# A change to a kernel

A Trainium2 kernel in Tile. Each change is traced through the code before it is run; then its result is given, and at the end why.

## The inputs

From the reference program:

~~~python
D_MODEL = 1024
BATCH = 1
SEQ = 128
DEPTH = 2
DEC_BATCH = 1
DEC_SEQ = 1024
PAST_LEN = 128
GRID_W = 64
EPS = 1e-6
D_CONV = 512
CONV_K = 31
NA_HEADS = 8
HEAD_DIM = 64
D_ATT = NA_HEADS * HEAD_DIM
NA_ROWS = 8
NA_COLS = 16
NA_QCB = 16
NA_KCB = NA_QCB + NA_COLS
ATT_SCALE = HEAD_DIM ** -0.5
Q_BLOCK = 128
D_IN_EVEN = 3 * D_CONV + 4 * D_ATT
SPLITS_EVEN = (D_CONV, 2 * D_CONV, 3 * D_CONV, 3 * D_CONV + D_ATT, 3 * D_CONV + 2 * D_ATT, 3 * D_CONV + 3 * D_ATT)
D_POOL = D_MODEL
POOL_WINDOWS = (2, 4, 8, 16)
POOL_GROUPS = 4
POOL_GD = D_POOL // POOL_GROUPS
kernel_name = 'hybrid_conv_natten_pool_diffusion_step'
_drawn_inputs = setup_inputs
def setup_inputs(seed: int = 0) -> dict:
    key = jax.random.key(seed)
    ks = jax.random.split(key, 32)
    def nrm(k, shape, s):
        return jax.random.normal(k, shape, jnp.float32) * s
    d = D_MODEL
    return {
        'x_prompt': nrm(ks[0], (BATCH, SEQ, d), 1.0),
        'x_sample': nrm(ks[1], (DEC_BATCH, DEC_SEQ, d), 1.0),
        'cache_k_0': nrm(ks[2], (DEC_BATCH, PAST_LEN, NA_HEADS, HEAD_DIM), 1.0),
        'cache_v_0': nrm(ks[3], (DEC_BATCH, PAST_LEN, NA_HEADS, HEAD_DIM), 1.0),
        'c': nrm(ks[4], (DEC_BATCH, d), 1.0),
        'c_ctx': nrm(ks[5], (d,), 1.0),
        'norm_g_0': 1.0 + nrm(ks[6], (d,), 0.02),
        'w_ada_0': nrm(ks[7], (d, 3 * d), 0.5 * d ** -0.5),
        'b_ada_0': nrm(ks[8], (3 * d,), 0.02),
        'w_in_0': nrm(ks[9], (d, D_IN_EVEN), d ** -0.5),
        'conv_w_0': nrm(ks[10], (CONV_K, D_CONV), CONV_K ** -0.5),
        'conv_b_0': nrm(ks[11], (D_CONV,), 0.01),
        'conv_ln_g_0': 1.0 + nrm(ks[12], (D_CONV,), 0.02),
        'conv_ln_b_0': nrm(ks[13], (D_CONV,), 0.01),
        'q_norm_0': 1.0 + nrm(ks[14], (HEAD_DIM,), 0.02),
        'k_norm_0': 1.0 + nrm(ks[15], (HEAD_DIM,), 0.02),
        'rpb_0': nrm(ks[16], (NA_HEADS, 2 * NA_ROWS - 1, 2 * NA_COLS - 1), 0.1),
        'w_out_0': nrm(ks[17], (D_CONV + D_ATT, d), (D_CONV + D_ATT) ** -0.5),
        'norm_g_1': 1.0 + nrm(ks[18], (d,), 0.02),
        'w_ada_1': nrm(ks[19], (d, 3 * d), 0.5 * d ** -0.5),
        'b_ada_1': nrm(ks[20], (3 * d,), 0.02),
        'w_in_1': nrm(ks[21], (d, 2 * D_POOL), d ** -0.5),
        'pool_w_1': nrm(ks[22], (POOL_GROUPS, POOL_GD, POOL_GD), POOL_GD ** -0.5),
        'pool_scale_1': 1.0 + nrm(ks[23], (D_POOL,), 0.02),
        'w_out_1': nrm(ks[24], (D_POOL, d), D_POOL ** -0.5),
    }
def setup_inputs(seed=0):
    import zlib
    import numpy as np
    out = dict(_drawn_inputs(seed))
    spreads = {}
    factors = {'cache_k_0': 7.048,
     'cache_v_0': 5.5,
     'norm_g_0': 2.836,
     'conv_b_0': 8.0,
     'conv_ln_g_0': 8.0,
     'conv_ln_b_0': 38.186,
     'q_norm_0': 8.0,
     'k_norm_0': 3.024,
     'rpb_0': 200.0,
     'norm_g_1': 8.0,
     'b_ada_1': 4.28,
     'pool_scale_1': 68.002}
    for name, (base, spread) in spreads.items():
        noise = np.random.default_rng([zlib.crc32(name.encode()), seed]).standard_normal(out[name].shape)
        drawn = base * np.exp(spread * noise) if base else spread * noise
        out[name] = jnp.asarray(drawn.astype(out[name].dtype))
    for name, factor in factors.items():
        out[name] = (out[name] * factor).astype(out[name].dtype)
    return out
~~~

## The kernel

This version passes the check below. Parts that the changes do not touch are left out, as marked.

~~~python
from collections import deque
from contextlib import ExitStack
import numpy as np
import concourse.bass as bass
import concourse.tile as tile
from concourse import mybir
from concourse.masks import make_identity
F32 = mybir.dt.float32
F32R = mybir.dt.float32r
AF = mybir.ActivationFunctionType
ALU = mybir.AluOpType
AX = mybir.AxisListType
P = 128
EPS = 1e-6
NEG = -1e30
D = 1024
G = 384
SLOT = 1536
WUNIT = 1024
V_C, V_CC, V_NG, V_BA, V_CB, V_LG, V_LB, V_PS, V_QN, V_KN = 0, 8, (16, 48), (24, 56), 80, 84, 88, 92, 100, 101
# ... lines 21 to 24 left out
def body(tc, A, O):
    nc = tc.nc
    with ExitStack() as ctx:
        const = ctx.enter_context(tc.tile_pool(name="const", bufs=1))
        wp = ctx.enter_context(tc.tile_pool(name="wp", bufs=2))
# ... lines 30 to 34 left out
def _body(tc, nc, A, O, const, wp, arena, tmpp, smp, psp):
    ve, se, gp, te, sy = nc.vector, nc.scalar, nc.gpsimd, nc.tensor, nc.sync
# ... lines 37 to 40 left out
    def slot(i, dtype=F32, name="s"):
        return arena.tile([P, SLOT], dtype, tag=f"S{i}", bufs=1, name=nm(name))
    def bank(tag):
        return psp.tile([P, 512], F32, tag=tag, bufs={"mm": 4, "tp": 2, "cv": 2}[tag], name=nm(tag))
# ... lines 45 to 54 left out
    def f(ap):
        return ap.bitcast(F32)
# ... lines 57 to 69 left out
    for r0, src, n in (
        (V_C, A["c"][0], 8), (V_CC, A["c_ctx"], 8), (V_NG[0], A["norm_g_0"], 8), (V_BA[0], A["b_ada_0"], 24),
    ):
        (se if r0 == V_CC else sy).dma_start(rows[r0 : r0 + n, :P], src.rearrange("(r p) -> r p", p=P))
    XS = (12, 13, 14, 15, 17, 19, 20, 12, 13)
    def x_src(t):
        return A["x_prompt"][0] if t == 8 else A["x_sample"][0, t * P : (t + 1) * P, :]
# ... lines 77 to 80 left out
    def rstd_of(ss, n, scale, width=1):
# ... lines 82 to 93 left out
        se.activation(slot(18, name="junk")[:, :D], xt[t], AF.Square, accum_out=ss)
# ... lines 95 to 100 left out
    V = const.tile([P, NV], F32, name="V")
# ... lines 102 to 109 left out
    ve.tensor_scalar(sc.rearrange("p k c -> p c k"), cu.rearrange("p (c k) -> p c k", c=2), 0.5, None, ALU.mult)
    vq = const.tile([P, 12], F32, name="vq")
    qn8, lgh, lbh = vq[:, 0:1], vq[:, 1:5], vq[:, 5:9]
    kn = V[:, V_KN : V_KN + 1]
# ... lines 114 to 116 left out
    late = [
        (rows2[r0 - NV0 : r0 - NV0 + n, :P], src.rearrange("(r p) -> r p", p=P))
        for r0, src, n in (
# ... lines 120 to 123 left out
    for r0, src in ((V_QN, A["q_norm_0"]), (V_KN, A["k_norm_0"])):
        late.append((
            rows2[r0 - NV0 : r0 - NV0 + 1, :P].rearrange("o (a d) -> o a d", a=2),
            src.unsqueeze(0).unsqueeze(0).broadcast_to([1, 2, 64]),
        ))
    late.append((knb, A["k_norm_0"].unsqueeze(0).broadcast_to([P, 64])))
    late.append((cwn[:31, :], A["conv_w_0"]))
    def late_vectors():
        ps = bank("tp")
        te.transpose(out=ps[:, : NV - NV0], in_=rows2[: NV - NV0, :P], identity=ident[: NV - NV0, : NV - NV0])
        ve.tensor_copy(V[:, NV0:], ps[:, : NV - NV0])
        ve.tensor_scalar(qn8, V[:, V_QN : V_QN + 1], 0.125, None, ALU.mult)
        ve.tensor_scalar(lgh, V[:, V_LG : V_LG + 4], 0.5, None, ALU.mult)
        ve.tensor_scalar(lbh, V[:, V_LB : V_LB + 4], 0.5, None, ALU.mult)
        ps = bank("tp")
        for c in range(4):
            te.transpose(out=ps[:, c * 32 : c * 32 + 31], in_=cwn[:31, c * P : (c + 1) * P], identity=ident[:31, :31])
        ve.tensor_scalar(convw[:, :, :31], ps[:, :P].rearrange("p (c k) -> p c k", c=4)[:, :, :31], 0.5, None, ALU.mult)
    def split(raw, n=WUNIT, c=256):
        hi = wp.tile([P, WUNIT], F32R, tag="whi", bufs=4, name=nm("whi"))
        lo = wp.tile([P, WUNIT], F32R, tag="wlo", bufs=4, name=nm("wlo"))
        se.copy(hi[:, :n], raw[:, :n])
        ve.tensor_tensor(lo[:, :n], raw[:, :n], f(hi[:, :n]), ALU.subtract)
        return hi.rearrange("p (k c) -> p k c", c=c), lo.rearrange("p (k c) -> p k c", c=c)
    W0_AT = {1: ((0, 0),), 2: ((0, 1), (1, 0)), 3: ((1, 1),)}
    def load_raw0(c, u):
        wi = A["w_in_0"]
        mem = slot((18, 20)[c], name="raw")[:, :WUNIT] if u else None
        return load_raw([wi[:, c * P : (c + 1) * P], wi[:, 512 + c * P : 512 + (c + 1) * P]], (4 * u,), mem)[0]
    def load_raw(srcs, at=None, mem=None):
        raws = []
        if srcs and srcs[0].shape[1] == 512:
            for k0 in range(0, srcs[0].shape[0] // P, 2):
                raw = wp.tile([P, WUNIT], F32, tag="raw", bufs=2, name=nm("raw"))
                sy.dma_start(raw.rearrange("p (k c) -> p k c", c=512), srcs[0][k0 * P : (k0 + 2) * P, :].rearrange("(k p) c -> p k c", p=P))
                raws.append((raw, WUNIT, 512))
            return raws
        nk = srcs[0].shape[0] // P if srcs else 0
        for k0 in at or range(0, nk, 4):
# ... lines 163 to 165 left out
            for s in srcs:
                w = s.shape[1]
                sy.dma_start(
# ... lines 169 to 172 left out
            raws.append((raw, n * 256))
# ... lines 174 to 188 left out
    def bg(ns):
        owed[0] += ns
        i = 0
        while owed[0] > 0 and i < len(streams):
            v = next(streams[i], 0)
# ... lines 194 to 200 left out
    def bg_until(cond):
        while streams and not cond():
            if next(streams[0], 0) == 0:
                del streams[0]
    def dma_later(dst, src):
        with tc.issue_after(last["x"]):
            last["d"] = sy.dma_start(dst, src)
    SH = [const.tile([P, 8, 2], F32, name=f"SH{l}") for l in range(2)]
    SC = [const.tile([P, 8, 2], F32, name=f"SC{l}") for l in range(2)]
    gsc = [tc.dram_tile([2, D], F32, name=f"gsc{l}") for l in range(2)]
    def fin_shift(l, dst, src, k0, n):
        b = V[:, V_BA[l] + k0 : V_BA[l] + k0 + n].unsqueeze(2).broadcast_to([P, n, 2])
        ve.tensor_tensor(dst[:, k0 : k0 + n, :], src, b, ALU.add)
    def fin_scale(l, dst, src, k0, n):
        b = V[:, V_BA[l] + 8 + k0 : V_BA[l] + 8 + k0 + n].unsqueeze(2).broadcast_to([P, n, 2])
        g = V[:, V_NG[l] + k0 : V_NG[l] + k0 + n].unsqueeze(2).broadcast_to([P, n, 2])
        ve.tensor_tensor(dst[:, k0 : k0 + n, :], src, b, ALU.add)
        ve.scalar_tensor_tensor(dst[:, k0 : k0 + n, :], dst[:, k0 : k0 + n, :], 1.0, g, ALU.add, ALU.mult)
    WAS = (0, 1, 2, 3, 4, 5, 6, 7, 8, 9, 10, 11, 16, 21, 22, 23)
    ads = [const.tile([P, P], F32, name=f"ads{i}") for i in range(2)]
    for t in ads:
        gp.memset(t, 0.0)
# ... lines 223 to 226 left out
    for m in range(4):
        for t in X_AT.get(m, ()):
            norm_x(t)
        for c, u in W0_AT.get(m, ()):
            first_w[c, u] = split(*load_raw0(c, u))
        for kh in range(2):
            for x in range(2):
                t = slot(WAS[4 * m + 2 * kh + x], name="wada")[:, :D].rearrange("p (k c) -> p k c", c=256)
                c0 = x * D + m * 256
                sy.dma_start(t, A["w_ada_0"][kh * 512 : (kh + 1) * 512, c0 : c0 + 256].rearrange("(k p) c -> p k c", p=P))
                wt[m, kh, x] = t
                if m and late:
                    sy.dma_start(*late.pop(0))
    def ada0(m):
        adp = bank("cv")
# ... lines 242 to 252 left out
        adt = bank("cv")
# ... lines 254 to 259 left out
    def ada_strips(l, col, n, fin):
        st = {}
        def step(k):
            w = slot(ADS[st_i[0] % len(ADS)], name="wad")[:, : 4 * n]
            st_i[0] += 1
            dma_later(w, A[f"w_ada_{l}"][k * P : (k + 1) * P, col : col + 4 * n])
            if k == 0:
                st["b"] = bank("tp")
            for q in range(4):
                r = 32 * q
                te.matmul(
                    st["b"][r : r + 2, :n], sc[:, k, :], w[:, q * n : (q + 1) * n],
                    start=(k == 0), stop=(k == 7), tile_position=(0, r),
                )
            if k == 7:
                fin(st["b"])
        for k in range(8):
            adq.append(lambda k=k: step(k))
    st_i = [0]
    def ada_steps(n=None):
        while adq and n != 0:
            adq.popleft()()
            n = None if n is None else n - 1
    def ada_cols(l, b, c0):
        t = tmp("adr")
        gp.memset(t[:98, :G], 0.0)
        for r in range(0, P, 32):
            ve.tensor_copy(t[r : r + 2, :G], b[r : r + 2, :G])
        o = bank("tp")
        for i in range(3):
            te.transpose(out=o[:, i * P : i * P + 98], in_=t[:98, i * P : (i + 1) * P], identity=ident[:98, :98])
        for q in range(4):
            i = 0
            while i < 3 and c0 + 3 * q + i < 16:
                c = c0 + 3 * q + i
                m = min(3 - i, 8 - c % 8)
                src = o[:, :G].rearrange("p (i x) -> p i x", i=3)[:, i : i + m, 32 * q : 32 * q + 2]
                if c < 8:
                    fin_shift(l, SH[l], src, c, m)
                else:
                    fin_scale(l, SC[l], src, c - 8, m)
                i += m
    def ada_gate(l, b, n, q0, a0):
        r, hb = tmp("gr"), tmp("gb")
        g0 = 0
        for q in range(q0, 4):
            a = a0 if q == q0 else 0
            p = slice(32 * q, 32 * q + 2)
            src = A[f"b_ada_{l}"][2 * D + g0 : 2 * D + g0 + n - a]
            sy.dma_start(hb[p, a:n], src.unsqueeze(0).broadcast_to([2, n - a]))
            ve.tensor_tensor(r[p, a:n], b[p, a:n], hb[p, a:n], ALU.add)
            ve.tensor_scalar(r[p, a:n], r[p, a:n], 0.5, None, ALU.mult)
            sy.dma_start(gsc[l][:, g0 : g0 + n - a], r[p, a:n])
            g0 += n - a
    def ada_rest():
# ... lines 315 to 317 left out
        ada_strips(0, 2 * D, 256, lambda b: ada_gate(0, b, 256, 0, 0))
        ada_strips(1, 0, G, lambda b: ada_cols(1, b, 0))
        ada_strips(1, 4 * G, G, fin11)
    def load_gates(l):
        gt = {}
        for c in range(2):
            for hf in range(2):
                gt[c, hf] = gtile(2 * c + hf)
                sy.dma_start(gt[c, hf], gsc[l][c : c + 1, hf * 512 : (hf + 1) * 512].broadcast_to([P, 512]))
        return gt
    def make_h(g, src, l, hs, then=None):
        for k in range(8):
            if then and k % 2 == 0:
                ada0(k // 2)
            b = bank("tp" if k % 2 == 0 or then else "cv")
            for i in range(3):
                te.transpose(out=b[:, i * P : (i + 1) * P], in_=src[i][:, k * P : (k + 1) * P], identity=ident)
            hi, lo = hsl(hs, 0, k, g), hsl(hs, 1, k, g)
            t = tmp("h")
            for a, e, c in ((0, G, 0),) if g < 2 else ((0, 256, 0), (256, G, 1)):
                s, o = SC[l][:, k, c : c + 1], SH[l][:, k, c : c + 1]
                se.activation(t[:, a:e], b[:, a:e], AF.Identity, bias=o, scale=s)
            ve.tensor_copy(hi, t[:, :G])
            (ve if k % 2 else gp).tensor_tensor(lo, t[:, :G], f(hi), ALU.subtract)
            if then:
                then(k)
    def hslots(ids):
        return [
            tuple(slot(i, F32R, "h").rearrange("p (k t) -> p k t", t=G) for i in ids[2 * kh : 2 * kh + 2]) for kh in range(2)
# ... lines 347 to 353 left out
    vs = tc.dram_tile([D, 512], F32, name="vscr")
    y0d = tc.dram_tile([9 * P, D], F32, name="y0scr")
# ... lines 356 to 359 left out
    zc, za, qkn = {}, {}, {}
    ut = {}
    def silu2(ps, out, n=G):
        th = tmp("th")
        se.activation(th[:, :n], ps, AF.Tanh, scale=0.5)
        ve.scalar_tensor_tensor(out, th[:, :n], 1.0, ps, ALU.add, ALU.mult)
    NPTS = (6, 14, 15, 15)
    ready, done, accs = {}, [], {}
    def pool_tap(c, g, k):
        u = ut[c]
        if g not in zc:
            zc[g] = slot(18 + g, name="zc").rearrange("p (k t) -> p k t", t=G)
        z = zc[g][:, c, :]
        w = convw[:, c, k : k + 1]
        pr = z if k == 0 else gr[:, 1200 + (k % 2) * 400 : 1200 + (k % 2) * 400 + G]
        for off, n, o in PIECES[g]:
            src = u[:, off + k : off + k + n]
            if k == 0:
                se.activation(pr[:, o : o + n], src, AF.Identity, bias=V[:, V_CB + c : V_CB + c + 1], scale=w)
            else:
                se.activation(pr[:, o : o + n], src, AF.Copy, scale=w)
        if k:
            gp.tensor_tensor(z, z, pr, ALU.add)
    def tap(c, g, k):
        u = ut[c]
        if k == NPTS[c]:
            accs[c, g] = bank("cv")
        z = zc[g][:, c, :]
        for off, n, o in PIECES[g]:
            src = u[:, off + k : off + k + n]
            acc = accs[c, g][:, o : o + n]
            zp = z[:, o : o + n]
            ve.scalar_tensor_tensor(
                zp if k == 30 else acc, src, convw[:, c, k : k + 1], zp if k == NPTS[c] else acc, ALU.mult, ALU.add
            )
    def conv_stream():
        seq = [(c, g) for c in range(4) for g in range(3)]
        ahead = 0
        for i, (c, g) in enumerate(seq):
            while ready.get(c, 0) < min(3, g + 2):
# ... lines 400 to 403 left out
            for k in range(NPTS[c], 31):
                tap(c, g, k)
                if i + 1 < len(seq) and ahead < NPTS[seq[i + 1][0]] and ready.get(seq[i + 1][0], 0) >= min(3, seq[i + 1][1] + 2):
# ... lines 407 to 409 left out
            if g == 2:
                done.append(c)
    normed = []
    def ln_stream():
        for g in range(3):
            for v in layer_norm(g):
                yield v
            normed.append(g)
    def layer_norm(g):
        st, bs = {}, []
        def stats_in(i):
            b = bank("tp")
            for c in range(4):
                te.transpose(out=b[:, c * P : (c + 1) * P], in_=zc[g][:, c, i * P : (i + 1) * P], identity=ident)
            bs.append(b)
        def stats(i):
            b = bs.pop(0)
# ... lines 427 to 431 left out
            ve.tensor_scalar(mr, mv[:, 0:1], r, -1.0, ALU.mult, ALU.mult)
            y = gtile(i)
            se.activation(y, b, AF.Identity, bias=mr, scale=r)
            st[i] = y
        def act_in(c):
            b = bank("tp")
            for i in range(3):
                te.transpose(out=b[:, i * P : (i + 1) * P], in_=st[i][:, c * P : (c + 1) * P], identity=ident)
            bs.append(b)
        def act(c):
            b = bs.pop(0)
            x2 = tmp("x2")
            se.activation(x2[:, :G], b[:, :G], AF.Identity, bias=lbh[:, c : c + 1], scale=lgh[:, c : c + 1])
            th = tmp("th")
            se.activation(th[:, :G], x2[:, :G], AF.Tanh)
            ve.scalar_tensor_tensor(zc[g][:, c, :], th[:, :G], 1.0, x2[:, :G], ALU.add, ALU.mult)
# ... lines 448 to 461 left out
    def p_ab(c):
        def glu(c, g, pa_, pb_):
            if g == 0:
                ut[c] = slot(US[c], name="u")[:, :UW] if c < 3 else gr[:, :UW]
                gp.memset(ut[c][:, 0:15], 0.0)
                gp.memset(ut[c][:, 1039:1054], 0.0)
                gp.memset(ut[c][:, 1182:1197], 0.0)
            th = tmp("th")
            se.activation(th[:, :G], pb_[:, :G], AF.Tanh, scale=0.5)
            for a, n, d in ((0, G, 15 + g * G),) if g < 2 else ((0, 256, 15 + 768), (256, P, 1054)):
                ve.scalar_tensor_tensor(ut[c][:, d : d + n], th[:, a : a + n], 1.0, pa_[:, a : a + n], ALU.add, ALU.mult)
            ready[c] = g + 1
        def fn(W):
            for g in range(3):
                if c == 0 and g == 0:
                    bs = [(units[x], bank("mm"), bank("mm")) for x in range(2)]
# ... lines 478 to 486 left out
                elif c != 1 or g:
                    pa_, pb_ = bank("mm"), bank("mm")
# ... lines 489 to 497 left out
    def p_v(vb):
        def fn(W):
            for t in range(0, 9, 2):
                b = bank("mm")
# ... lines 502 to 504 left out
                if t == 8:
                    se.copy(VP[:, vb * 256 : (vb + 1) * 256], b[:, :256])
                else:
                    s = tmp("vst")
                    se.copy(s, b)
                    se.dma_start(
# ... lines 511 to 515 left out
            if vb == 1:
                se.dma_start(O[3][0], VP.rearrange("p (h d) -> p h d", d=64))
# ... lines 518 to 520 left out
    def p_qk(pr):
        def fn(W):
# ... lines 523 to 526 left out
            for t in range(0, 9, 2):
                n = min(2, 9 - t)
                b = bank("mm")
# ... lines 530 to 532 left out
                se.activation(sq[:, : n * 256], b[:, : n * 256], AF.Square)
                ss = small(4 * n, "ssq")
                ve.tensor_reduce(ss, sq[:, : n * 256].rearrange("p (h d) -> p h d", d=64), AX.X, ALU.add)
                r = rstd_of(ss, 64, 1.0 / 64, 4 * n)
                for i in range(n):
                    tt = t + i
                    if (tt // 3, pr // 2) not in qkn:
                        qkn[tt // 3, pr // 2] = slot(12 + (tt // 3) * 2 + pr // 2, name="qk").rearrange("p (t c) -> p t c", c=512)
                    ve.tensor_tensor(
# ... lines 542 to 544 left out
                        ALU.mult,
                    )
                if t == 8:
                    s = tmp("kst")
                    gp.tensor_tensor(
# ... lines 550 to 552 left out
                        ALU.mult,
                    )
                    gp.dma_start(O[2][0, :, 2 * pr : 2 * pr + 2, :], s[:, :P].rearrange("p (h d) -> p h d", d=64))
                bg(3200)
        return fn
    def p_gb(blk):
        def fn(W):
            if blk == 0:
                bg_until(lambda: len(done) >= 3)
                streams.append(ln_stream())
            for s in range(2):
                for g in range(3):
                    if g not in za:
                        za[g] = slot(21 + g, name="za").rearrange("p (k t) -> p k t", t=G)
                    b = bank("mm")
                    chain_ws(b[:, :G], W, s * P, h0, g)
                    silu2(b[:, :G], za[g][:, 2 * blk + s, :])
                    bg(1500)
        return fn
    def p_ga(W0, W1):
        for g in range(3):
            for i in range(4):
                b = bank("mm")
                chain_ws(b[:, :G], (W0, W1)[i // 2], (i % 2) * P, h0, g)
                bg(1500)
                bg_until(lambda: len(normed) > g)
                t2 = tmp("t2")
# ... lines 580 to 589 stand in the diff
        t = slot(16, name="neg")
        gp.memset(t[:, :1440], NEG)
        dma_later(TB.rearrange("a b c d e -> (a b) (c d e)"), t[:, :1440])
        rp = A["rpb_0"]
        cs = 3 * 8 * 15 * 32
        def fill(jt, cq, n, w0, dw, i0, di):
            dst = bass.AP(TB.tensor, TB.offset + cq * cs + jt * 3840 + w0, [[32, 120], [cs + dw, n], [1, 16]])
            src = bass.AP(rp.tensor, rp.offset + i0, [[31, 120], [di, n], [1, 16]])
            sy.dma_start(dst, src)
        fill(0, 0, 8, 0, 0, 15, -1)
        fill(0, 8, 8, 0, 1, 7, 0)
        fill(1, 0, 16, 0, 1, 7, 0)
        fill(2, 0, 8, 8, 1, 7, 0)
        fill(2, 8, 8, 16, 0, 7, -1)
    EX = tc.dram_tile([8, 16, 3, 8, 256], F32, name="texp")
    def bias_windows():
        for m in range(8):
            sy.dma_start(
                EX[m].rearrange("q j h k -> (q j h) k"),
                TB[:, :, :, 7 - m : 15 - m, :].rearrange("q j h r w -> (q j h) (r w)"),
            )
    hold = {}
# ... lines 612 to 616 left out
    def bias_init(hf):
        for e in range(2):
            bias[hf, e] = slot(BS[hf][e], name="bias").rearrange("p (j k) -> p j k", k=512)
            win = bias[hf, e][:, :, 128:512] if hf == 0 else bias[hf, e][:, :, 0:384]
            cx = bias[hf, e][:, :, 0:128] if hf == 0 else bias[hf, e][:, :, 384:512]
            (gp if hf else ve).memset(win, NEG)
            (gp if hf else ve).memset(cx, 0.0)
    def bias_load(pr, hf):
        runs = ((0, 5), (5, 6), (6, 7), (7, 8)) if hf == 0 else ((0, 1), (1, 2), (2, 3), (3, 4), (4, 8))
        for e in range(2):
            h = 2 * pr + e
            for a, b in runs:
                off = 128 + RS[0][a] * 32 if hf == 0 else (RS[1][a] - 4) * 32
                m = 7 - DR0[hf][a]
                sy.dma_start(
# ... lines 632 to 644 left out
                dma_later(d[:, : 32 - rot, :], s[:, rot:, :])
                dma_later(d[:, 32 - rot :, :], s[:, :rot, :])
    def v_windows():
        for j in range(4):
            sy.dma_start(
                vwd[j, 0:4].rearrange("x (r w) c -> (x r) (w c)", r=4),
                vs.rearrange("(g w) c -> g w c", w=64)[:, CB[j] : CB[j] + 32, :].rearrange("g w c -> g (w c)"),
            )
    def v_load(pr):
        vw = {}
        for jj in range(2):
            x = VS[pr % 2][jj]
            t = (slot(x, name="vw") if x is not None else gr_tile())[:, :1280].rearrange("p (x c) -> p x c", c=P)
            sy.dma_start(t, vwd[2 * jj : 2 * jj + 2, :, :, pr * P : (pr + 1) * P].rearrange("j x m c -> m (j x) c"))
            for j in range(2):
                vw[2 * jj + j] = [t[:, 5 * j + x, :] for x in range(5)]
        return vw
    qkT = {}
    H = (slice(0, 64), slice(64, 128))
    def prep(pr):
        st = {}
# ... lines 666 to 698 stand in the diff
            se.copy(hv, cx)
# ... lines 700 to 709 stand in the diff
            g = a // G
            m = min(n, (g + 1) * G - a)
            out.append((za[g][:, c, a - g * G : a - g * G + m], m))
            a, n = a + m, n - m
        return out
    def scores(step):
        pr, hf, j0 = step
        qh, ql, kh, kl, _ = qkT[pr]
        o = 0 if hf == 0 else 512
        ps, sts = [], []
        def matmuls(i):
            j = j0 + i
            bs = [bank("mm"), bank("mm")]
            qo = slice(hf * 512 + j * P, hf * 512 + (j + 1) * P)
            for n, (q, k) in enumerate(((qh, kh), (qh, kl), (ql, kh))):
                for e in range(2):
                    kv = k[H[e], o : o + 1024].rearrange("p (r c) -> p r c", c=64)[:, :, CB[j] : CB[j] + 32]
                    te.matmul(bs[e].rearrange("p (r c) -> p r c", c=32), q[H[e], qo], kv, start=(n == 0), stop=(n == 2))
            ps.append(wp.tile([P, 2, 512], F32, tag="whi", bufs=4, name=nm("p")))
            sts.append(small(8, "st"))
            for e in range(2):
                ve.tensor_tensor_reduce(
                    out=ps[i][:, e, :], in0=bs[e], in1=bias[hf, e][:, JT[j], :], scale=-1.0, scalar=3e38, op0=ALU.add, op1=ALU.min,
                    accum_out=sts[i][:, e : e + 1],
                )
        def exp(i, e):
            p, st = ps[i][:, e, :], sts[i]
            se.activation(p, p, AF.Exp, bias=st[:, e : e + 1], scale=-1.0, accum_out=st[:, 2 + e : 3 + e])
        def norm(i):
            st = sts[i]
            ve.reciprocal(st[:, 4:6], st[:, 2:4])
            for e in range(2):
                gp.tensor_scalar(ps[i][:, e, :], ps[i][:, e, :], st[:, 4 + e : 5 + e], 0.0, ALU.mult, ALU.add)
        return matmuls, exp, norm, ps
    def turn(tb, p):
        for x in range(4):
            te.transpose(out=tb[:, x * P : (x + 1) * P], in_=p[:, x * P : (x + 1) * P], identity=ident)
    def values(step, pts, vw):
        pr, hf, j0 = step
        ob = bank("cv")
        order = (4, 0, 1, 2) if hf == 0 else (1, 2, 3, 4)
        for i in range(2):
            for n, x in enumerate(order):
                for e in range(2):
                    te.matmul(
                        ob[64 * e : 64 * e + 64, i * P : (i + 1) * P], vw[j0 + i][x][:, 64 * e : 64 * e + 64],
                        pts[i][:, e, n * P : (n + 1) * P], start=(n == 0), stop=(n == 3),
                    )
        def gate():
            r = 0
            for zp, m in za_tok(pr, hf * 512, 512):
                nr = m // 64
                zv = zp.rearrange("p (r c) -> p r c", c=64)[:, :, 16 * j0 : 16 * j0 + 32].rearrange("p r (j c) -> p r j c", j=2)
                ov = ob[:, : 2 * P].rearrange("p (j r c) -> p r j c", j=2, c=16)[:, r : r + nr, :, :]
                ve.tensor_tensor(zv, ov, zv, ALU.mult)
                r += nr
        return gate
    def prompt_attention(pr):
# ... lines 768 to 774 stand in the diff
            for e in range(2):
                ve.tensor_reduce(st[:, e : e + 1], bs[e][:, :P], AX.X, ALU.max)
# ... lines 777 to 801 stand in the diff
            bias_init(0)
# ... lines 803 to 809 stand in the diff
                hold["V"] = v_load(0)
    def first_scores():
        mm, ex, norm, ps = hold["S"] = scores(STEPS[0])
        for i in range(2):
            mm(i)
# ... lines 815 to 829 stand in the diff
        E = mybir.EngineType
        with tc.manual_schedule(engines={E.PE, E.Activation, E.DVE}):
            attention_steps()
# ... lines 833 to 863 stand in the diff
                gate()
            if s == n - 1:
# ... lines 866 to 900 stand in the diff
        hi = [slot(i, F32R, "wrh").rearrange("p (k c) -> p k c", c=512) for i in ids[:3]]
        lo = [slot(i, F32R, "wrl").rearrange("p (k c) -> p k c", c=512) for i in ids[3:]]
        rvs = []
        def load(k0):
            raw = wp.tile([P, WUNIT], F32, tag="raw", bufs=2, name=nm("raw"))
            rvs.append(raw.rearrange("p (k c) -> p k c", c=512))
            sy.dma_start(rvs[-1], A[f"w_out_{l}"][k0 * P : (k0 + 2) * P, 512:1024].rearrange("(k p) c -> p k c", p=P))
        for k0 in range(0, 2 * ahead, 2):
            load(k0)
        yield hi, lo
        for k0 in range(0, 8, 2):
            rv = rvs[k0 // 2]
            for k in (k0, k0 + 1):
                if k % 2 and l:
                    se.copy(hi[k // 3][:, k % 3, :], rv[:, k - k0, :])
                else:
                    gp.tensor_scalar(hi[k // 3][:, k % 3, :], rv[:, k - k0, :], 1.0, 0.0, ALU.mult, ALU.add)
                ve.tensor_tensor(lo[k // 3][:, k % 3, :], rv[:, k - k0, :], f(hi[k // 3][:, k % 3, :]), ALU.subtract)
            if k0 + 2 * ahead < 8:
                load(k0 + 2 * ahead)
            yield hi, lo
    def zsplit(zt, t, ids):
# ... lines 923 to 932 stand in the diff
            for i, (p, q) in enumerate(((0, 0), (0, 1), (1, 0))):
                te.matmul(b[:, c0 : c0 + n], zs[p][:, k, :], WL[k // 2][q][:, k % 2, c0 : c0 + n], start=(k == 0 and i == 0), stop=(k == 7 and i == 2))
        return b
    def out_right(zs, WR):
        b = bank("mm")
        for k in range(8):
            for i, (p, q) in enumerate(((0, 0), (0, 1), (1, 0))):
                te.matmul(b, zs[p][:, k, :], WR[q][k // 3][:, k % 3, :], start=(k == 0 and i == 0), stop=(k == 7 and i == 2))
        return b
    def add_gated(y, b, hf, gate):
        t = tmp("og")
        ve.tensor_tensor(t, b, gate, ALU.mult)
        yv = y[:, hf * 512 : (hf + 1) * 512]
# ... lines 946 to 968 stand in the diff
            s2 = small(2, "ss2")
            for hf in range(2):
                j = tmp("junk")
                se.activation(j, y[:, hf * 512 : (hf + 1) * 512], AF.Square, accum_out=s2[:, hf : hf + 1])
            ss = small(1, "ss")
            ve.tensor_tensor(ss, s2[:, 0:1], s2[:, 1:2], ALU.add)
            r = rstd_of(ss, D, 1.0 / D)
            ve.tensor_scalar(y, y, r, None, ALU.mult)
            xn.append(y)
            if t % 3 == 2:
                g = t // 3
                h1[g] = hslots(H1S[g])
                make_h(g, xn, 1, h1)
                xn = []
    def out1(WL, WR, gate, z1):
        pend = None
        for t in range(9):
            y = slot((17, 16, 0, 1)[t % 4], name="y")[:, :D]
            sy.dma_start(y, y0d[t * P : (t + 1) * P, :])
            zs = zsplit(z1, t, ((19, 22), (13, 15))[t % 2])
            c = 1 if t == 8 else 0
            if t < 8:
                add_gated(y, out_left(zs, WL), 0, gate[c, 0])
                add_gated(y, out_right(zs, WR), 1, gate[c, 1])
                gp.dma_start(O[1][0, t * P : (t + 1) * P, :], y)
            else:
                for a, n in ((512, 512), (0, 256), (256, 256)):
                    b = out_right(zs, WR) if a == 512 else out_left(zs, WL, a, n)
                    o = tmp("og")
                    yv = y[:, a : a + n]
                    ve.tensor_tensor(o[:, :n], b[:, a % 512 : a % 512 + n], gate[c, a // 512][:, a % 512 : a % 512 + n], ALU.mult)
                    ve.tensor_tensor(yv, yv, o[:, :n], ALU.add)
                    sy.dma_start(O[0][0, :, a : a + n], yv)
    Z1S = ((20, 4), (23, 5), (8, 9))
    UPS = (0, 1)
    DS = ((2, 3), (6, 7))
# ... lines 1005 to 1007 left out
    def p_u(gi_):
        def fn(W):
            w = 2 << gi_
            for s in range(2):
                u = slot(UPS[s], name="up")[:, :PUW]
                gp.memset(u[:, 0:PU0], 0.0)
                gp.memset(u[:, PU0 + 1024 : PU1], 0.0)
                gp.memset(u[:, PU1 + P : PUW], 0.0)
                for g in range(3):
                    b = bank("mm")
                    chain_ws(b[:, :G], W, s * P, h1, g)
                    if g < 2:
                        se.copy(u[:, PU0 + g * G : PU0 + (g + 1) * G], b[:, :G])
                    else:
                        se.copy(u[:, PU0 + 768 : PU0 + 1024], b[:, :256])
                        se.copy(u[:, PU1 : PU1 + P], b[:, 256:G])
                    bg(2500)
                hi, lo = (slot(i, F32R, "d")[:, : 3 * G] for i in DS[s])
                dd[s] = (hi, lo)
                streams.append(pool_stream(u, hi, lo, w))
        return fn
    def pool_stream(u, hi, lo, w):
        for seg in SEG:
            pool_seg(u, seg, hi, lo, w)
            yield 1000.0 + 500 * w.bit_length()
    def pool_seg(u, seg, hi, lo, w):
        g, x0, n, o, first, last = seg
        src, s0 = u, 0
        m = 1
        while m < w:
# ... lines 1038 to 1044 left out
            ve.tensor_tensor(t[:, :k], src[:, s0 + a0 : s0 + a0 + k], src[:, s0 + b0 : s0 + b0 + k], ALU.add)
            src, s0 = t, -lo_
            m *= 2
        sv = src[:, s0 + x0 : s0 + x0 + n]
        if first:
            e = sv[:, : w // 2]
            ve.tensor_tensor(e, e, corr[w][:, : w // 2], ALU.mult)
        if last and w > 2:
            e = sv[:, n - (w // 2 - 1) :]
            ve.tensor_tensor(e, e, corr[w][:, w // 2 : w - 1], ALU.mult)
        ve.scalar_tensor_tensor(sv, sv, 1.0 / w, u[:, x0 : x0 + n], ALU.mult, ALU.subtract)
        c0 = g * G + o
        se.copy(hi[:, c0 : c0 + n], sv)
        ve.tensor_tensor(lo[:, c0 : c0 + n], sv, f(hi[:, c0 : c0 + n]), ALU.subtract)
    def p_g(gi_):
        def fn(W):
            for s in range(2):
                k = 2 * gi_ + s
                for g in range(3):
                    if (g, k // 4) not in z1:
                        z1[g, k // 4] = slot(Z1S[g][k // 4], name="z1").rearrange("p (k t) -> p k t", t=G)
                    b = bank("mm")
# ... lines 1067 to 1070 left out
    def p_pool(gi_):
        def fn(W):
            bg_until(lambda: False)
            for s in range(2):
                k = 2 * gi_ + s
                for g in range(3):
                    b = bank("mm")
# ... lines 1078 to 1084 left out
                    zv = z1[g, k // 4][:, k % 4, :]
                    ve.scalar_tensor_tensor(zv, b[:, :G], V[:, V_PS + k : V_PS + k + 1], zv, ALU.mult, ALU.mult)
# ... lines 1087 to 1089 left out
    for c in range(4):
        items.append(([wi0[:, c * P : (c + 1) * P], wi0[:, 512 + c * P : 512 + (c + 1) * P]], p_ab(c)))
    for vb in range(2):
        items.append(([wi0[:, 2560 + vb * 256 : 2560 + (vb + 1) * 256]], p_v(vb)))
    for pr in range(4):
        items.append(([wi0[:, 1536 + pr * P : 1536 + (pr + 1) * P], wi0[:, 2048 + pr * P : 2048 + (pr + 1) * P]], p_qk(pr)))
    for blk in range(2):
        items.append(([wi0[:, 3072 + blk * 256 : 3072 + (blk + 1) * 256]], p_gb(blk)))
    def keep(key, then=None):
        def fn(W):
            hold[key] = W
# ... lines 1101 to 1103 left out
    items.append(([wi0[:, 1024:1280]], keep("GA")))
    items.append(([wi0[:, 1280:1536]], lambda W: p_ga(hold["GA"], W)))
    L0_AT = len(items) + 1
    items.append(([], lambda W: attention()))
    items.append(([A["w_out_0"][0:512, 0:512]], keep("L0")))
    def go_out0():
        out0(hold["L0"] + hold["L1"], hold["R"], hold["gate"])
    items.append(([A["w_out_0"][512:1024, 0:512]], keep("L1", go_out0)))
    for gi_ in range(4):
        items.append(([wi1[:, gi_ * 256 : (gi_ + 1) * 256]], p_u(gi_)))
        items.append(([wi1[:, 1024 + gi_ * 256 : 1024 + (gi_ + 1) * 256]], p_g(gi_)))
        items.append(([A["pool_w_1"][gi_]], p_pool(gi_)))
    items.append(([A["w_out_1"][0:512, 0:512]], keep("L0")))
    def go_out1():
        *_, WR = load_right(1, (10, 11, 12, 14, 18, 21))
        gate = load_gates(1)
        out1(hold["L0"] + hold["L1"], WR, gate, z1)
    items.append(([A["w_out_1"][512:1024, 0:512]], keep("L1", go_out1)))
    ada_rest()
    streams.append(conv_stream())
# ... lines 1124 to 1132 left out
    for i in range(len(items)):
        a, b = ahead.get(i, (1, 2))
# ... lines 1135 to 1147 left out
def kernel(**inputs):
# ... lines 1149 to 1157 left out
    for i, shape in enumerate(_OUTS):
        a_out.append(nc.dram_tensor(f"out_{i}", shape, mybir.dt.float32, kind="ExternalOutput").ap())
# ... lines 1160 to 1163 left out
~~~

## The check

Each version is built for the chip and then run in the instruction-level simulator with its race detector on. The run must end, and the outputs must be finite and agree with the reference within bounds. A version can fail by a data race, a semaphore race, a deadlock, NaN or inf, wrong values, a read of memory that it has not written, or a refusal by the build. The simulator fills memory that was never written with NaN and refuses most reads of bytes that still belong to an earlier tile. Tile gives a tile its slot at its first write; tiles of one tag take their slots in the order in which the code first writes them, while other ready work may be reordered; a deadlock over slots is found when the kernel is built.

## Change 1, to the kernel above

~~~diff
--- before.py
+++ after.py
@@ -580,10 +580,8 @@
                 silu2(b[:, :G], t2[:, :G])
                 z = zc[g][:, i, :]
                 ve.tensor_tensor(z, z, t2[:, :G], ALU.mult)
-                if g == 2 and i == 1:
+                if g == 2 and i == 2:
                     first_scores()
-                if g == 2 and i == 2:
-                    first_turned()
             attention_ahead(g)
     TB = tc.dram_tile([16, 3, 8, 15, 32], F32, name="tbias")
     def bias_table():
@@ -666,33 +664,31 @@
         def two_parts(b, hi, lo, sc_):
             se.activation(hi, b, AF.Copy, scale=sc_)
             return lambda: ve.scalar_tensor_tensor(lo, b, sc_, f(hi), ALU.mult, ALU.subtract)
-        def q_half(i):
+        def q_half(i, tag):
             if i == 0:
                 st["q"] = [slot(x, F32R, "q")[:, :D] for x in QS[pr % 2]]
-            b = bank("cv")
+            b = bank(tag)
             for t in range(4):
                 o = b.rearrange("p (j r c) -> p r j c", j=4, c=16)[:, 2 * t : 2 * t + 2, :, :]
                 te.transpose(out=o, in_=qk_at(4 * i + t, pr)[:, 0:P], identity=ident)
             o = slice(i * 512, (i + 1) * 512)
             return two_parts(b, st["q"][0][:, o], st["q"][1][:, o], qn8)
-        def k_half(i):
-            b = bank("cv")
+        def k_half(i, tag):
+            b = bank(tag)
             for t in range(4):
                 te.transpose(out=b[:, t * P : (t + 1) * P], in_=qk_at(4 * i + t, pr)[:, P : 2 * P], identity=ident)
             if i == 0:
                 st["k"] = [slot(x, F32R, "k") for x in KS[pr % 2]]
             o = slice(256 + i * 512, 768 + i * 512)
             return two_parts(b, st["k"][0][:, o], st["k"][1][:, o], kn)
-        def rest():
+        def rest(tag):
             qc = tmp("qc")
             ck = qc[:, 2 * P : 3 * P]
             last["ck"] = sy.dma_start(ck, A["cache_k_0"][0].rearrange("m h d -> m (h d)")[:, pr * P : (pr + 1) * P]).ins
-            b = bank("cv")
+            b = bank(tag)
             te.transpose(out=b[:, 0:P], in_=qk_at(8, pr)[:, 0:P], identity=ident)
             te.transpose(out=b[:, P : 2 * P], in_=qk_at(8, pr)[:, P : 2 * P], identity=ident)
             te.transpose(out=b[:, 2 * P : 3 * P], in_=ck, identity=ident)
-            se.activation(qc[:, 0:P], b[:, 0:P], AF.Copy, scale=qn8)
-            se.activation(qc[:, P : 2 * P], b[:, P : 2 * P], AF.Copy, scale=kn)
             cx = b[:, 2 * P : 3 * P].rearrange("p (r w) -> p r w", w=32).unsqueeze(2).broadcast_to([P, 4, 2, 32])
             kh, kl = st["k"]
             hv, lv = (x[:, 0:256].rearrange("p (r a w) -> p r a w", a=2, w=32) for x in (kh, kl))
@@ -700,10 +696,12 @@
             qkT[pr] = (*st["q"], kh, kl, qc[:, : 2 * P])
             def later():
                 ve.tensor_tensor(lv, cx, f(hv), ALU.subtract)
+                ve.tensor_scalar(qc[:, 0:P], b[:, 0:P], qn8, None, ALU.mult)
+                ve.tensor_scalar(qc[:, P : 2 * P], b[:, P : 2 * P], kn, None, ALU.mult)
                 for x in (kh, kl):
                     gp.tensor_scalar(x[:, 1280:1536], f(x[:, 0:256]), 1.0, 0.0, ALU.mult, ALU.add)
             return later
-        return [lambda: q_half(0), lambda: q_half(1), lambda: k_half(0), lambda: k_half(1), rest]
+        return [lambda x: q_half(0, x), lambda x: q_half(1, x), lambda x: k_half(0, x), lambda x: k_half(1, x), rest]
     def za_tok(c, a, n):
         out = []
         while n > 0:
@@ -768,7 +766,7 @@
         qp = qkT[pr][4]
         pp = tmp("pp")
         st = small(8, "st")
-        def first():
+        def first(tag):
             bs = [bank("cv"), bank("tp")]
             for e in range(2):
                 te.matmul(bs[e][:, :P], qp[64 * e : 64 * e + 64, :P], qp[64 * e : 64 * e + 64, P : 2 * P], start=True, stop=True)
@@ -777,25 +775,26 @@
             ve.tensor_scalar(st[:, 2:4], st[:, 0:2], -1.0, None, ALU.mult)
             for e in range(2):
                 se.activation(pp[:, e * P : (e + 1) * P], bs[e][:, :P], AF.Exp, bias=st[:, 2 + e : 3 + e], accum_out=st[:, 4 + e : 5 + e])
-        def second():
-            ve.reciprocal(st[:, 6:8], st[:, 4:6])
-            for e in range(2):
-                gp.tensor_scalar(pp[:, e * P : (e + 1) * P], pp[:, e * P : (e + 1) * P], st[:, 6 + e : 7 + e], 0.0, ALU.mult, ALU.add)
-        def third():
-            tb = bank("tp")
+            def later():
+                ve.reciprocal(st[:, 6:8], st[:, 4:6])
+                for e in range(2):
+                    gp.tensor_scalar(pp[:, e * P : (e + 1) * P], pp[:, e * P : (e + 1) * P], st[:, 6 + e : 7 + e], 0.0, ALU.mult, ALU.add)
+            return later
+        def second(tag):
+            tb = bank(tag)
             for e in range(2):
                 te.transpose(out=tb[:, e * P : (e + 1) * P], in_=pp[:, e * P : (e + 1) * P], identity=ident)
-            se.copy(pp[:, 2 * P : 4 * P], tb[:, : 2 * P])
-        def fourth():
-            ob = bank("cv")
+            return lambda: ve.tensor_copy(pp[:, 2 * P : 4 * P], tb[:, : 2 * P])
+        def third(tag):
+            ob = bank(tag)
             for e in range(2):
                 te.matmul(
                     ob[64 * e : 64 * e + 64, :P], VP[:, pr * P + 64 * e : pr * P + 64 * e + 64], pp[:, (2 + e) * P : (3 + e) * P],
                     start=True, stop=True,
                 )
             zv = za[2][:, pr, 256:384]
-            ve.tensor_tensor(zv, ob[:, :P], zv, ALU.mult)
-        return first, second, third, fourth
+            return lambda: ve.tensor_tensor(zv, ob[:, :P], zv, ALU.mult)
+        return first, second, third
     STEPS = [(pr, hf, j0) for pr in range(4) for hf in range(2) for j0 in (0, 2)]
     def attention_ahead(g):
         if g == 0:
@@ -803,7 +802,7 @@
             bias_load(0, 0)
         elif g == 1:
             for piece in prep(0):
-                piece()()
+                piece("cv")()
             bias_init(1)
             bias_load(0, 1)
             with tc.issue_after(last["ck"]):
@@ -815,15 +814,6 @@
             for e in range(2):
                 ex(i, e)
             norm(i)
-    def first_turned():
-        pt = hold["T"] = new_pt()
-        for x in range(4):
-            tb = bank(("tp", "cv")[x % 2])
-            turn(tb, hold["S"][3][x // 2][:, x % 2, :])
-            if x % 2:
-                ve.tensor_copy(pt[x // 2][:, x % 2, :], tb)
-            else:
-                se.copy(pt[x // 2][:, x % 2, :], tb)
     def new_pt():
         return [wp.tile([P, 2, 512], F32, tag="wlo", bufs=4, name=nm("pt")) for _ in range(2)]
     def attention():
@@ -833,31 +823,40 @@
     def attention_steps():
         nonlocal gr
         n = len(STEPS)
-        sc_, vw, pts = {0: hold["S"]}, {0: hold["V"]}, {0: hold["T"]}
-        pieces, later, right = [], [], None
+        sc_, vw, pts = {0: hold["S"]}, {0: hold["V"]}, {}
+        right = load_right(0, (13, 15, 17, 2, 3, 4))
         for s in range(n + 1):
             i, pr = s % 4, s // 4
-            while later:
-                later.pop(0)()
+            last_ = pr == 3
             nxt = None
             if s + 1 < n:
                 nxt = sc_[s + 1] = scores(STEPS[s + 1])
                 nxt[0](0)
                 nxt[0](1)
-                nxt[1](0, 0)
-                nxt[1](0, 1)
-                nxt[1](1, 0)
                 if pr < 3 and i in (0, 2):
                     bias_load(pr + 1, i // 2)
             if i == 0 and pr < 4:
                 pieces = prep(pr + 1) if pr < 3 else []
                 prompt = prompt_attention(pr)
-            if s >= n - 1:
-                out0_zs(s - n + 1)
+                ab = ([*prompt, None], [None] * 4) if last_ else ((pieces[0], pieces[2], pieces[4], prompt[1]), (pieces[1], pieces[3], prompt[0], prompt[2]))
+            if s == n - 2:
+                zs_part(0, 0)
+            if s == n - 1:
+                zs_part(0, 1)
+                zs_part(1, 0)
+                zs_part(1, 1)
             if s == n:
                 out0_ahead(1)
                 units[L0_AT] = [split(*r) for r in raws[L0_AT]]
+            if nxt:
+                nxt[1](0, 0)
+            a = ab[0][i]("cv") if s < n and ab[0][i] else None
             gate = values(STEPS[s - 1], pts.pop(s - 1), vw[STEPS[s - 1][0]]) if s else None
+            if nxt:
+                nxt[1](0, 1)
+                nxt[1](1, 0)
+            if a:
+                a()
             if nxt:
                 nxt[2](0)
             if gate:
@@ -866,35 +865,33 @@
                 out0_ahead(0)
             if s == n:
                 break
-            if s:
-                ps = sc_.pop(s)[3]
-                pt = pts[s] = new_pt()
-                tbs = [bank("tp"), bank("tp"), bank("cv")]
-                for x in range(3):
-                    turn(tbs[x], ps[x // 2][:, x % 2, :])
-                for x in range(2):
-                    se.copy(pt[0][:, x, :], tbs[x])
+            ps = sc_.pop(s)[3]
+            pt = pts[s] = new_pt()
+            tbs = [bank("tp"), bank("tp"), bank("cv")]
+            for x in range(3):
+                turn(tbs[x], ps[x // 2][:, x % 2, :])
+            for x in range(2):
+                se.copy(pt[0][:, x, :], tbs[x])
             if nxt:
                 nxt[1](1, 1)
-            if s:
-                tb = bank("tp")
-                turn(tb, ps[1][:, 1, :])
-                se.copy(pt[1][:, 0, :], tbs[2])
-                ve.tensor_copy(pt[1][:, 1, :], tb)
+            b = ab[1][i]("tp") if ab[1][i] else None
+            tb = bank("tp")
+            turn(tb, ps[1][:, 1, :])
+            se.copy(pt[1][:, 0, :], tbs[2])
+            ve.tensor_copy(pt[1][:, 1, :], tb)
             if nxt:
                 nxt[2](1)
-            prompt[i]()
-            for piece in pieces[2 * i : 2 * i + 2]:
-                later.append(piece())
+            if b:
+                b()
             if i == 2 and pr < 3:
                 vw[pr + 1] = v_load(pr + 1)
-            if s == n - 6:
-                right = load_right(0, (13, 15, 17, 2, 3, 4))
-            if s == n - 4:
+            if n - 6 <= s < n - 1:
+                hold["R"] = next(right)
+            if s == n - 3:
                 gr = gr_tile()
                 hold["gate"] = load_gates(0)
-            if n - 6 <= s < n - 1:
-                hold["R"] = next(right)
+                y_of(0)
+                y_of(1)
             if s == n - 2:
                 raws[L0_AT] = load_raw(items[L0_AT][0])
     def load_right(l, ids, ahead=2):
@@ -923,10 +920,12 @@
         g, a = t // 3, (t % 3) * P
         hi, lo = (slot(i, F32R, "zs")[:, :D].rearrange("p (k t) -> p k t", t=P) for i in ids)
         for kh in range(2):
-            src = zt[g, kh][:, :, a : a + P]
-            se.copy(hi[:, 4 * kh : 4 * kh + 4, :], src)
-            ve.tensor_tensor(lo[:, 4 * kh : 4 * kh + 4, :], src, f(hi[:, 4 * kh : 4 * kh + 4, :]), ALU.subtract)
+            zpart((hi, lo), zt[g, kh][:, :, a : a + P], kh)
         return hi, lo
+    def zpart(zs, src, kh):
+        hi, lo = (z[:, 4 * kh : 4 * kh + 4, :] for z in zs)
+        se.copy(hi, src)
+        ve.tensor_tensor(lo, src, f(hi), ALU.subtract)
     def out_left(zs, WL, c0=0, n=512):
         b = bank("mm")
         for k in range(8):
@@ -946,23 +945,27 @@
         gp.tensor_tensor(yv, yv, t, ALU.add)
     h1 = {}
     H1S = ((10, 11, 12, 14), (18, 21, 19, 22), (13, 15, 17, 16))
+    first_out, zs0, y0 = {}, {}, {}
     def y_of(t):
-        y = slot((0, 1, 8, 16)[t % 4], name="y")[:, :D]
-        sy.dma_start(y, x_src(t))
-        return y
-    first_out, zs0 = {}, {}
-    def out0_zs(t):
-        zs0[t] = zsplit({(g, kh): (zc, za)[kh][g] for g in range(3) for kh in range(2)}, t, ((5, 6), (7, 9))[t % 2])
+        y0[t] = slot((0, 1, 6, 16)[t % 4], name="y")[:, :D]
+        sy.dma_start(y0[t], x_src(t))
+    def zs_part(t, kh):
+        g, a = t // 3, (t % 3) * P
+        if t not in zs0:
+            zs0[t] = [slot(i, F32R, "zs")[:, :D].rearrange("p (k t) -> p k t", t=P) for i in ((5, 8), (7, 9))[t % 2]]
+        zpart(zs0[t], (zc, za)[kh][g][:, :, a : a + P], kh)
     def out0_ahead(t):
-        first_out[t] = (y_of(t), out_right(zs0[t], hold["R"]))
+        first_out[t] = out_right(zs0[t], hold["R"])
     def out0(WL, WR, gate):
         xn = []
         for t in range(9):
             c = 1 if t == 8 else 0
             if t not in first_out:
-                out0_zs(t)
-            zs = zs0[t]
-            y, b = first_out.get(t) or (y_of(t), out_right(zs, WR))
+                zs_part(t, 0)
+                zs_part(t, 1)
+                y_of(t)
+            zs, y = zs0[t], y0[t]
+            b = first_out.get(t) or out_right(zs, WR)
             add_gated(y, b, 1, gate[c, 1])
             add_gated(y, out_left(zs, WL), 0, gate[c, 0])
             gp.dma_start(y0d[t * P : (t + 1) * P, :], y)
~~~

### Trace

1. Hunks in order.
 - `p_ga`: `first_scores()` moves from `i == 1` to `i == 2` at g = 2; `first_turned()` goes. Touches tags whi, mm.
 - `prep`: each piece takes a bank tag. In `rest` the two qc writes move from ACT to DVE, into `later`.
 - `prompt_attention`: four parts become three, each returning deferred work. Touches pp, st, za[2], cv and tp.
 - `attention_ahead`: `piece("cv")()`. `first_turned` is deleted.
 - `attention_steps`: step 0 is turned inside the loop; table `ab` places the pieces; zs parts at s = 14 and 15; gates and `y_of` at s = 13; `right` is made at the start.
 - `zsplit`/`zpart`: a refactor.
 - out0: y slots (0,1,6,16), zs slots (5,8),(7,9), dicts `y0` and `zs0`.

2. `first_scores` and whi. Each 1024x256 unit gives two whi tiles, so GA and W1 fill all four. Does step 0's `ps` find slots at i = 2? W0 is read for i = 0, 1 only, so at g = 2 its two whi tiles are finished after i = 1. The two `ps` tiles take them. Step 1's scores come in attention, after W1. `hold["T"]` has no remaining reader, since `pts` starts as `{}` and is filled in iteration 0. Closed.

3. wlo and whi in the loop. At s, `values(s-1)` reads pts[s-1], then `new_pt()` takes two more; pts[s-2] was read in iteration s-1. Four buffers suffice for s = 0, 1 and 15. At s = 16 `split(*r)` takes two wlo while pts[15] holds two; pts[14] went in iteration 15. ps[s] is read by `turn` in iteration s, before step s+2 writes whi. Closed.

4. Are PE, ACT and DVE, held to code order by `manual_schedule`, able to wait on each other in a circle over banks? Trip s = 0: matmuls take four mm banks, released by `tensor_tensor_reduce` on DVE. `pieces[0]("cv")` has hi on ACT at once and lo on DVE at `a()`. There is no values call. tbs takes tp, tp, cv; the ACT copies of tbs[0] and tbs[1] follow. `pieces[1]("tp")` needs one of those copies, already issued. `tb` needs the other. Then come `se.copy` of tbs[2] and the DVE copy of tb, and `b()` releases the last tp. No earlier instruction needs a later one.

5. Trip s = 6 (i = 2): `rest("cv")`, then `values` takes the other cv. tbs[2] takes the bank that `a()` released. `first` takes cv (ob's, released by `gate()` on DVE earlier) and tp (tbs[0]'s, ACT copy earlier). Its reduce, negation and Exp are all issued before `tb`, which takes tbs[1]'s tp. The reciprocal in its `later` follows the Exp. Closed. Trip s = 12: `first` is `a`, taking cv and tp before values; the Exp frees tp before tbs on ACT. s = 13 is second("cv"), s = 14 third("cv"), s = 15 None. `pieces` is not indexed when `last_` is true. At s = 16 the guard `s < n` precedes `ab[0][i]`. Closed.

6. Order of pieces. Pieces 0 to 4 run in order at i = 0, 0, 1, 1, 2. `qkT[pr + 1]` is set at i = 2 and first read at i = 3 by `scores(STEPS[s + 1])`, and the copy to columns 1280:1536 is issued by `later` in the same trip i = 2. Closed.

7. The qc overlap. Formerly `first(pr)` read qc at i = 0, before `rest(pr+1)` took a new one at i = 2. Now `rest(pr+1)` runs as `a` and `first(pr)` as `b` in the same trip. Does this deadlock if qc has one buffer? The `ck` DMA would wait for `first`'s matmuls, which sit behind `rest`'s transposes on PE: a cycle. The buffer count of `tmp` is left out. Printed evidence: arena 24 x 6 KiB and wp 40 KiB leave about 24 KiB of the 208 KiB; VP, gr and the const tiles take most of that. With at least thirteen tmp names of 2 KiB or less, one tag each would hardly fit, so a shared tag is likely. After prep(0)'s qc, `t2` and `th` are still needed together at g = 2 while qc lives, so a shared tag has at least three buffers. Trip i = 2 needs two qc, and pp after `first`'s matmuls. Not proved, but likely closed.

8. Prompt values. qc columns are written by `ve.tensor_scalar` with [P,1] scalars from PSUM to SBUF, legal on VectorE, before `first` reads them. pp is written by Exp, normalised on gp, and transposed at i = 3. `second`'s copy is on DVE at `a()`, ahead of `third`. za[2] is multiplied once. GpSimd here touches pp and `st`, both in SBUF; the Trainium skill's PSUM page bars it from PSUM. The `st` tile now lives inside one trip, shorter than before. Closed.

9. zs slots. zs_part(0,0) at s = 14 writes slots 5 and 8 on ACT and DVE after `scores(STEPS[15])`'s matmuls. Q, K and bias of pr = 3 have then had their last read in code order. Only vw[3] lives on, to values(15) at s = 16. If 8, 7 or 9 held vw[3], ACT (for 7) or DVE (for 8 and 9) would wait for values(15), which needs pts[15] from later ACT and DVE copies: a deadlock. VS is left out. k_half allocates its slots after its transposes, which fits a K slot at 12, and slots 14 and 16 fall free after prep(1), just as v_load(1) is issued at s = 2. The first `y` use of 16 is at t = 3. This points to vw[1] and vw[3] outside 0 to 11, but the line is not printed.

10. zs data. kh = 0 is zc, final after `p_ga`. kh = 1 at s = 15 reads za[0] tokens 0 to 255, head pair 3 gated by values(12) and (13) in trips 13 and 14. Closed.

11. y and gates. `y_of(0)` and `y_of(1)` are DMAs at s = 13 into slots 0 and 1, so any wait for Q, K or bias is off the three fixed engines. `load_gates` moves later, from 12 to 13, after vw[2]'s last read by values(11) in trip 12. In `out0`, t = 2 takes zs (5,8) after t = 0's `out_left`, and y slot 6; H1S holds neither 6 nor 8. `first_out.get(t) or out_right` uses y0[t], set in both branches. Closed.

12. `load_right` is a generator, so creating it early runs nothing. Nexts at s = 10 to 14 give loads, then four k0 rounds. Slots 13, 15 and 17 were last read by `rest` at s = 10; the first write is at s = 11. raws[L0_AT] follows the last round at s = 14. hold["R"] is complete before out0_ahead(0) at s = 15. Closed.

13. Weighing: no printed line shows a fault. The riskiest new accesses are the qc overlap and the earlier zs writes, both possible deadlocks that rest on left-out tables. For the first, the three tmp tiles needed by `t2`, `th` and a live qc speak for room; for the second, scores(15)'s matmuls precede `zs_part(0, 0)`. The forecast is a pass, with deadlock as the remaining risk.

Verdict before the run: it passes the check (chance of passing: 75 in 100).

### Result

The version passed the check. It also gave the right result on a Trainium2 chip.

## Why change 1 passed

A near version read memory that it had not written, or went out of bounds:

~~~text
RuntimeError: Attempt to read data for sbuf tensor wrh_815_6186 (id: 544) accessed memory that's potentially conflicting with
  - qk_363_3584 (line 42, 
~~~

From that version to this one:

~~~diff
--- before.py
+++ after.py
@@ -886,5 +886,5 @@
             if i == 2 and pr < 3:
                 vw[pr + 1] = v_load(pr + 1)
-            if s >= n - 5 and s < n:
+            if n - 6 <= s < n - 1:
                 hold["R"] = next(right)
             if s == n - 3:
~~~

The place that the near version breaks is the timing of the `load_right` generator against `out0_ahead(0)` at s = n - 1 = 15. The first `next(right)` only loads raw and yields; the next four run k0 = 0, 2, 4, 6. With `if n - 6 <= s < n - 1:` the calls fall at s = 10, 11, 12, 13, 14, so the last weights are split at s = 14, before `out_right` reads all eight k at s = 15.

The near version's `if s >= n - 5 and s < n:` made the calls at 11 to 15. The call at s = 15 stands below `out0_ahead(0)` in the loop, so k = 6 and 7 were read before the code wrote them. They are `hi[k // 3]` = `hi[2]`, in slot 17, and that tile has no earlier write. Slot 17 is also a `qk` slot: 12 + 2 * 2 + 1. The message names a `wrh` read against a `qk` tile; that it is this pair in slot 17 is likely, since the printed part gives no slot.

The deciding rule is the check's own, shown by the message: most reads may not reach bytes that an earlier tile still owns. Starting at s = 10 is also safe for `qk`: `rest` for pair 3 reads it at s = 10, and the first split follows at s = 11.

The trace in hindsight. Step 12 decided it: five calls at s = 10 to 14, one load and four rounds, complete before s = 15. That is exactly what the near version breaks. One detail of step 12 is false: `rest` reads only token tile 8, through `qk_at(8, pr)`, which is slot 17. Slots 13 and 15 hold tiles 0 to 5 and were last read by `k_half` at s = 9, so the first write at s = 11 still comes after every read.

Step 8 is false for the last pair: "transposed at i = 3" holds for pr 0 to 2; for pr = 3 `second` runs at s = 13, i = 1, as step 5 had it. Nothing depends on it.

Step 13 ranked the `qc` overlap and the early zs writes as riskiest and passed over the generator count. Steps 7 and 9 rested on left-out lines, the buffer count of `tmp` and the table `VS`, and guessed both. The pass settles that neither deadlocks; it does not show the counts.

To carry over. When a generator that writes a tile in rounds is advanced from a loop, count the `next` calls, including a first one that only loads, and check that the last round stands before the first full read, in trip and in place within the trip.
